# A change to a kernel

A Trainium2 kernel in Tile. Each change is traced through the code before it is run; then its result is given, and at the end why.

## The inputs

From the reference program:

~~~python
D_MODEL = 1024
BATCH = 1
SEQ = 256
DEPTH = 2
N_SUB = 3
HALF_STEP = 0.5
D_FF = 2816
CONV_WIDTH = 4
EPS = 1e-6
LRU_WIDTH = D_MODEL
LRU_HEADS = 8
LRU_BLOCK = LRU_WIDTH // LRU_HEADS
LRU_C = 8.0
SSD_WIDTH = D_MODEL
SSD_HEADDIM = 64
SSD_HEADS = SSD_WIDTH // SSD_HEADDIM
SSD_GROUPS = 2
SSD_STATE = 128
SSD_CHUNK = 128
SSD_CONV_DIM = SSD_WIDTH + 2 * SSD_GROUPS * SSD_STATE
HYB_SPLITS = (LRU_WIDTH, 2 * LRU_WIDTH, 2 * LRU_WIDTH + SSD_WIDTH, 2 * LRU_WIDTH + SSD_WIDTH + SSD_CONV_DIM)
HYB_IN = HYB_SPLITS[-1] + SSD_HEADS
HYB_OUT = LRU_WIDTH + SSD_WIDTH
MLSTM_WIDTH = 2 * D_MODEL
MLSTM_HEADS = 4
MLSTM_HEADDIM = MLSTM_WIDTH // MLSTM_HEADS
MLSTM_QKV_BLOCK = 4
MLSTM_CHUNK = 64
N_EVEN = (DEPTH + 1) // 2
N_ODD = DEPTH // 2
DEPTH_2 = 4
N_MIXERS = 3
BLOCK = 128
ROPE_THETA = 10000.0
NORM_EPS = 1e-6
A_HEADS = 8
A_HEAD_DIM = D_MODEL // (2 * A_HEADS)
A_V_DIM = 2 * A_HEAD_DIM
A_IN = 4 * A_HEADS * A_HEAD_DIM + A_HEADS * A_V_DIM
B_HEADS = 16
C_HEADS = 16
def setup_inputs(seed=0):
    out = dict(first_inputs(seed))
    for name, value in second_inputs(seed + 1).items():
        if name != "x":
            out[name + "_2"] = value
    return out
def setup_inputs(seed=0):
    import zlib
    import numpy as np
    out = dict(_drawn_inputs(seed))
    spreads = {}
    factors = {'lru_ba': 22.84, 'lru_bx': 8.0, 'c_sinks_2': 3.873}
    for name, (base, spread) in spreads.items():
        noise = np.random.default_rng([zlib.crc32(name.encode()), seed]).standard_normal(out[name].shape)
        drawn = base * np.exp(spread * noise) if base else spread * noise
        out[name] = __import__('jax').numpy.asarray(drawn.astype(out[name].dtype))
    for name, factor in factors.items():
        out[name] = (out[name] * factor).astype(out[name].dtype)
    return out
~~~

## The kernel

This version passes the check below. Parts that the changes do not touch are left out, as marked.

~~~python
import contextlib
import math
import numpy as np
import concourse.bacc as bacc
import concourse.bass as bass
import concourse.tile as tile
from concourse import mybir
from concourse.bass_utils import run_bass_kernel_spmd
F32 = mybir.dt.float32
F32R = mybir.dt.float32r
BF16 = mybir.dt.bfloat16
I32 = mybir.dt.int32
AF = mybir.ActivationFunctionType
ALU = mybir.AluOpType
AX = mybir.AxisListType
PSUM = bass.MemoryType.PSUM
P = 128
T = 256
D = 1024
ND = 8
FF = 2816
NF = 22
EPS = 1e-6
NEG = -1.0e30
def _ft(w):
    k, f = w.shape
    return w.reshape(k // P, P, f // P, P).transpose(2, 1, 0, 3).reshape(f // P, P, k)
def _pv(v):
    return v.reshape(-1, P).T
def _vmov(w):
    f = w.shape[1]
    a = w.reshape(2, 4, P, f // 512, 512).transpose(3, 0, 2, 1, 4)
    return a.reshape(f // 512, 2, P, 4 * 512)
def _blockdiag(w):
    n = w.shape[0] // 32
    out = np.zeros((n, 32, 4, 32, 4), w.dtype)
    i = np.arange(32)
    out[:, i, :, i, :] = w.reshape(n, 32, 4, 4).transpose(1, 0, 2, 3)
    return out.reshape(n, P, P)
_CONST_COLS = {}
_VEC_COLS = {}
def _constants():
# ... lines 43 to 57 left out
    parts = {
# ... lines 59 to 61 left out
        "inv": np.tile(inv, 4)[:, None],
# ... lines 63 to 70 left out
    def rep(a):
        a = np.asarray(a).reshape(1, -1)
        return np.broadcast_to(a, (P, a.shape[1]))
    def padc(a):
        out = np.zeros((P, 1), a.dtype)
        out[: a.size, 0] = a
        return out
    def conv(w):
        return w.reshape(4, -1, P).transpose(2, 1, 0).reshape(P, -1)
# ... lines 80 to 111 left out
def layout(z):
# ... lines 113 to 142 left out
    for n, cnt in (("a", 2), ("b", 1)):
        w = z[f"{n}_w_in_2"]
        o[f"{n}qk"] = np.stack([np.concatenate([_ft(w[i][:, :D]), _ft(w[i][:, D:2 * D])], axis=2) for i in range(cnt)])
        o[f"{n}v"] = np.stack([_vmov(w[i][:, 2 * D:]) for i in range(cnt)])
        o[f"{n}out"] = np.stack([_ft(z[f"{n}_w_out_2"][i]) for i in range(cnt)])
    w = z["c_w_in_2"][0]
    k0, k1 = w[:, 1024:1088], w[:, 1088:1152]
    o["cin"] = _ft(np.concatenate([k0, k0, k1, k1, w[:, 1152:], w[:, :1024]], axis=1))
    o["cout"] = _ft(z["c_w_out_2"][0])
    return {k: np.ascontiguousarray(v) for k, v in o.items()}
class Net:
    def __init__(self, nc, tc, a, out, es, dbg=None, stop=99, only2=False):
        self.nc, self.tc, self.a, self.out, self.es = nc, tc, a, out, es
        self.dbg, self.stop, self.nsub, self.only2 = dbg, stop, 0, only2
        self.pieces, self.nload, self.nuse, self.loaded = self.stream(), 0, 0, []
        self.act_prev, self.act_cur = [], []
        pool = lambda n, b, **k: es.enter_context(tc.tile_pool(name=n, bufs=b, **k))
        self.p_raw = pool("raw", 5)
        self.p_w = pool("w", 6)
        self.p_one = pool("one", 1)
        self.p_t = pool("t", 73)
        self.p_e = pool("e", 12)
        self.p_e5 = pool("e5", 3)
        self.p_s = pool("s", 14)
        self.p_s8 = pool("s8", 56)
        self.p_mod = pool("mod", 1)
        self.p_mm = pool("mm", 4, space=PSUM)
        self.p_ax = pool("ax", 4, space=PSUM)
    def t(self, dt=F32, w=T):
        return self.p_t.tile([P, 260], dt, name="t")[:, :w]
    def e(self, w=384, dt=F32):
        return self.p_e.tile([P, 384], dt, name="e")[:, :w]
    def e5(self):
        return self.p_e5.tile([P, 512], F32, name="e5")
    def s(self, w):
        if w <= 8:
            return self.p_s8.tile([P, 8], F32, name="s8")[:, :w]
        return self.p_s.tile([P, 32], F32, name="s")[:, :w]
    def mm_bank(self):
        return self.p_mm.tile([P, 512], F32, name="mm")
    def ax(self):
        return self.p_ax.tile([P, 512], F32, name="ax")
    def order(self, ins):
        for p in self.act_prev:
            self.tc.add_manual_dep(
                ins.ins, p,
                mybir.DependencyInfo(mybir.DependencyClass.NoSync, mybir.DependencyReason.DATA),
                reason="table order")
        self.act_cur.append(ins.ins.name)
    def group(self):
        if self.act_cur:
            self.act_prev, self.act_cur = self.act_cur, []
    def lut(self, *args, **kw):
        self.order(self.nc.scalar.activation(*args, **kw))
    def vec(self, n, i=None, w=1):
        a, b = _VEC_COLS[n]
        return self.vecs[:, a:b] if i is None else self.vecs[:, a + i: a + i + w]
    def con(self, n):
        a, b = _CONST_COLS[n]
        return self.cons[:, a:b]
    def bcast(self, ap, shape):
        return ap.to_broadcast(shape)
    def stream(self):
        a = self.a
        half = lambda t: [t[:, i:min(i + 1024, t.shape[-1])] for i in range(0, t.shape[-1], 1024)]
        out = []
        def ffn(i):
            for f in range(NF):
                out.extend(half(a["fgu"][i, f]))
            rows(a["fdn"][i])
        def rows(w):
            for t in range(w.shape[0]):
                out.extend(half(w[t]))
        for l in range(2):
            ffn(2 * l)
            if l == 0:
                out.append(a["hdt"])
                rows(a["hin"])
                rows(a["hout"])
            else:
                rows(a["mup"])
                rows(a["mdn"])
            ffn(2 * l + 1)
        if self.only2:
            out.clear()
        for i in range(4):
            if i % 3 == 0:
                rows(a["av"][i // 3, 0])
                rows(a["aqk"][i // 3])
                rows(a["av"][i // 3, 1])
                rows(a["aout"][i // 3])
            elif i == 1:
                rows(a["bv"][0, 0])
                rows(a["bqk"][0])
                rows(a["bv"][0, 1])
                rows(a["bout"][0])
            else:
                rows(a["cin"])
                rows(a["cout"])
            ffn(4 + i)
        return out
    def fetch(self):
        if self.nload >= len(self.pieces):
            return
        nc, ap = self.nc, self.pieces[self.nload]
        n = ap.shape[-1]
        raw = self.p_raw.tile([P, 1024], F32, name="raw")
        nc.sync.dma_start(out=raw[:, :n], in_=ap)
        hi = self.p_w.tile([P, 1024], F32R, name="hi")
        nc.scalar.copy(hi[:, :n], raw[:, :n])
        lo = self.p_w.tile([P, 1024], F32R, name="lo")
        nc.vector.tensor_sub(lo[:, :n], raw[:, :n], hi[:, :n].bitcast(F32))
        self.loaded.append((hi, lo))
        self.nload += 1
    def chunk(self, ahead=4):
        while self.nload <= self.nuse + ahead and self.nload < len(self.pieces):
            self.fetch()
        c = self.loaded[self.nuse]
        self.loaded[self.nuse] = None
        self.nuse += 1
        return c
    def mm3(self, ps, st, mv, first, last):
        mm = self.nc.tensor.matmul
        mm(ps, st[0], mv[0], start=first, stop=False, skip_group_check=True)
        mm(ps, st[0], mv[1], start=False, stop=False, skip_group_check=True)
        mm(ps, st[1], mv[0], start=False, stop=last, skip_group_check=True)
    def proj(self, movs, *jobs, m=P):
        n = len(movs)
        for k in range(n):
            c = k * m
            for ps, (hi, lo), first in jobs:
                self.mm3(ps, (hi[:, c:c + m], lo[:, c:c + m]), movs[k], first and k == 0, k == n - 1)
    def split(self, src, scale=None, w=T):
        nc = self.nc
        h, l = self.t(F32R, w), self.t(F32R, w)
        if scale is None:
            nc.scalar.copy(h, src)
            nc.vector.tensor_sub(l, src, h.bitcast(F32))
        else:
            nc.scalar.activation(h, src, AF.Copy, scale=scale)
            nc.vector.scalar_tensor_tensor(out=l, in0=src, scalar=scale, in1=h.bitcast(F32),
                                           op0=ALU.mult, op1=ALU.subtract)
        return h, l
    def rsqrt(self, out, v, n):
        nc = self.nc
        ti = self.p_s8.tile([P, 8], I32, name="s8")[:, :n]
        nc.vector.tensor_scalar(out=ti, in0=v.bitcast(I32), scalar1=1, scalar2=None, op0=ALU.logical_shift_right)
        nc.vector.tensor_scalar(out=out.bitcast(I32), in0=ti, scalar1=-1.0, scalar2=float(0x5F3759DF),
                                op0=ALU.mult, op1=ALU.add)
        self.newton(out, v, n, 3)
    def newton(self, out, v, n, steps):
        nc = self.nc
        tmp = self.s(n)
        for _ in range(steps):
            nc.vector.tensor_tensor(out=tmp, in0=out, in1=out, op=ALU.mult)
            nc.vector.scalar_tensor_tensor(out=tmp, in0=tmp, scalar=-0.5, in1=v, op0=ALU.mult, op1=ALU.mult)
            nc.vector.scalar_tensor_tensor(out=out, in0=tmp, scalar=1.5, in1=out, op0=ALU.add, op1=ALU.mult)
# ... lines 300 to 314 left out
    def sq_add(self, acc, src):
        nc = self.nc
        if acc is None:
            acc = self.t()
            nc.scalar.activation(acc, src, AF.Square)
        else:
            q = self.t()
            nc.scalar.activation(q, src, AF.Square)
            nc.vector.tensor_add(acc, acc, q)
        return acc
    def ssq_tok(self, accs):
        ps = self.ax()
        for i, acc in enumerate(accs):
            for b in range(2):
                self.nc.tensor.matmul(ps[:, b:b + 1], acc[:, b * P:(b + 1) * P], self.con("ones")[:, 0:1],
                                      start=(b == 0 and i == 0), stop=(i == len(accs) - 1), skip_group_check=True)
        return ps[:, 0:2]
    def rstd_tok(self, accs, n, table=False):
        nc = self.nc
        ps = self.ssq_tok(accs)
# ... lines 335 to 344 left out
    def bc_tok(self, r, both=False):
        nc = self.nc
        ps = self.ax()
        for b in range(2):
            nc.tensor.matmul(ps[:, b * P:(b + 1) * P], r[:, b:b + 1].to_broadcast([P, P]), self.con("ident"),
                             start=(b == 0), stop=True, skip_group_check=True)
        R = self.t()
        nc.scalar.copy(R, ps[:, :T])
        return (ps[:, :T], R) if both else R
    def setup(self):
        nc, a = self.nc, self.a
        nv, ncn = a["vec"].shape[1], a["consts"].shape[1]
        self.vecs = self.p_one.tile([P, nv], F32, name="vecs")
        self.cons = self.p_one.tile([P, ncn], F32, name="cons")
        self.xt = self.p_one.tile([P, ND, T], F32, name="xt")
        self.hh = self.p_one.tile([P, ND, 258], F32R, name="hh")
        self.hl = self.p_one.tile([P, ND, 258], F32R, name="hl")
        self.cact = self.p_one.tile([P, D], F32, name="cact")
        nc.sync.dma_start(out=self.cact, in_=a["cb"])
        nc.scalar.activation(self.cact, self.cact, AF.Silu)
        self.eps = self.p_one.tile([P, 1], F32, name="eps")
        nc.vector.memset(self.eps, EPS)
        self.identb = self.p_one.tile([P, P], BF16, name="identb")
        self.maskb = self.p_one.tile([P, 5 * P], BF16, name="maskb")
        mo = lambda i, w=1: self.maskb[:, i * P:(i + w) * P]
        self.m_st, self.m_qkx, self.m_qk, self.m_qkb = mo(0), mo(1), mo(2), mo(2, 3)
    def setup_rest(self):
        nc, a = self.nc, self.a
        nc.sync.dma_start(out=self.xt, in_=a["x"])
        nc.sync.dma_start(out=self.vecs, in_=a["vec"])
        nc.sync.dma_start(out=self.cons, in_=a["consts"])
    def setup_masks(self):
        nc = self.nc
        nc.vector.tensor_copy(self.identb, self.con("ident"))
        for o, n in ((0, 512), (512, 128)):
            m = self.e5()
            nc.sync.dma_start(out=m[:, :n], in_=self.a["masks"][:, o:o + n])
            nc.vector.tensor_copy(self.maskb[:, o:o + n], m[:, :n])
    def ada_begin(self):
        self.mods = [self.p_mod.tile([P, 24], F32, name=f"mod{i}") for i in range(6)]
        order = list(range(8, 16)) + list(range(8)) + list(range(16, 24))
        self.ada_list = [(i, t) for i in range(6) for t in order]
        self.nada = 0
    def ada(self, cnt):
        nc = self.nc
        for _ in range(cnt):
            if self.nada >= len(self.ada_list):
                return
            i, t = self.ada_list[self.nada]
            raw = self.p_raw.tile([P, 1024], F32, name="raw")
            nc.sync.dma_start(out=raw, in_=self.a["ada"][i // 3, (i % 3) * 24 + t])
            nc.vector.scalar_tensor_tensor(out=raw, in0=raw, scalar=1.0, in1=self.cact, op0=ALU.mult, op1=ALU.mult,
                                           accum_out=self.mods[i][:, t:t + 1])
            self.nada += 1
    def ada_to(self, n):
        self.ada(n - self.nada)
    def ada_shift_scale(self, i):
        nc, m = self.nc, self.mods[i]
        b = self.vec("ada_b")[:, i * 24: i * 24 + 24]
        sh = self.p_mod.tile([P, ND, 2], F32, name=f"sh{i}")
        G = self.p_mod.tile([P, ND], F32, name=f"G{i}")
        nc.vector.tensor_add(G, m[:, 8:16], b[:, 8:16])
        g = self.vec("norm_g")[:, i * 8:i * 8 + 8]
        nc.vector.scalar_tensor_tensor(out=G, in0=G, scalar=1.0, in1=g, op0=ALU.add, op1=ALU.mult)
        nc.vector.memset(sh, 0.0)
        nc.vector.tensor_add(sh[:, :, 0], m[:, 0:8], b[:, 0:8])
        return G, sh
    def ada_gate(self, i, half):
        nc, m = self.nc, self.mods[i]
        b = self.vec("ada_b")[:, i * 24 + 16: i * 24 + 24]
        gt = self.p_mod.tile([P, ND], F32, name=f"gt{i}")
        nc.vector.tensor_add(gt, m[:, 16:24], b)
        nc.vector.tensor_scalar(out=gt, in0=gt, scalar1=half, scalar2=half, op0=ALU.mult, op1=ALU.add)
        return gt
# ... lines 419 to 433 left out
    def x_stats(self):
        acc = None
        for d in range(ND):
            acc = self.sq_add(acc, self.xt[:, d, :])
        return acc
    def dump(self):
        self.nsub += 1
        if self.dbg is not None:
            self.nc.sync.dma_start(out=self.dbg[self.nsub - 1], in_=self.xt)
    def col(self, ps):
        c = self.s(1)
        self.nc.vector.tensor_copy(c, ps[:, T:T + 1])
        return c
# ... lines 447 to 468 left out
    def down(self, movs, ahead=4):
        py = self.mm_bank()[:, :T]
        for k in range(len(movs)):
            if k % 8 == 0:
                hi, lo = self.chunk(ahead)
            c = (k % 8) * P
            self.mm3(py, (hi[:, c:c + P], lo[:, c:c + P]), movs[k], k == 0, k == len(movs) - 1)
        return py
    def down1(self, movs, gate, side):
        for d in range(ND):
            py = self.down(movs)
            x = self.xt[:, d, :]
            self.nc.vector.scalar_tensor_tensor(out=x, in0=py, scalar=gate[:, d:d + 1], in1=x,
                                                op0=ALU.mult, op1=ALU.add)
            side(1 if d % 2 else 2)
    def conv(self, ps, R, wname, bname, i, func):
        nc = self.nc
        c = self.col(ps)
        pad = self.p_t.tile([P, 260], F32, name="t")
# ... lines 488 to 499 left out
    def evict(self, ps, R):
        c = self.col(ps)
        y = self.t()
        self.nc.vector.tensor_mul(y, ps[:, :T], R())
        return y, c
    def tr(self, dst, src):
        n = src.shape[0]
        self.nc.tensor.transpose(dst, src, self.con("ident")[:n, :n])
    def pair1(self, h, m=P):
        ch = [self.chunk(), self.chunk()]
        pb = [self.mm_bank(), self.mm_bank()]
        for p, c in zip(pb, ch):
            self.proj(h, (p[:, :258], c, True))
        return pb
# ... lines 514 to 516 left out
        mm = nc.tensor.matmul
        self.group()
        ch = self.chunk()
        ps = self.mm_bank()
# ... lines 521 to 527 left out
        pt = self.ax()
# ... lines 529 to 582 left out
        xs = xb[4:]
# ... lines 584 to 601 left out
        def states(i):
            py = self.ax()
            xt = xtok[i]
            for c in range(2):
                o, ex = 64 * c, heads.pop(2 * i + c)
                mm(py[o:o + 64, 0:T], xt[:, o:o + 64], ex[:, 0:T], start=True, stop=False, skip_group_check=True)
                mm(py[o:o + 64, P:T], xt[:, P + o:P + o + 64], ex[:, T:384], start=False, stop=True,
                   skip_group_check=True)
            y = xs[i]
            nc.vector.scalar_tensor_tensor(out=y, in0=y, scalar=self.vec("ssd_d", i), in1=py[:, :T],
                                           op0=ALU.mult, op1=ALU.add)
            yss.append(y)
# ... lines 614 to 648 left out
        def recur(n):
            al, th, om = self.t(), rr[n], self.t()
            self.lut(al, rr[n], AF.Exp, scale=spl[:, n:n + 1])
            self.lut(th, rr[n], AF.Tanh, scale=spl[:, n:n + 1])
            nc.scalar.activation(om, al, AF.Square)
            nc.vector.scalar_tensor_tensor(out=om, in0=om, scalar=1.0, in1=th, op0=ALU.add, op1=ALU.mult)
            lru.append((al, om))
# ... lines 656 to 701 left out
    def mlstm(self, h, R):
        nc, a = self.nc, self.a
        ident, ones = self.con("ident"), self.con("ones")
        mm = nc.tensor.matmul
# ... lines 706 to 708 left out
        for src, dst, fresh in ((0, 0, True), (1, 0, False), (2, 1, True)):
            wg = self.e5()
            nc.sync.dma_start(out=wg, in_=a["mwg"][src])
            wg = wg.rearrange("p (n o g) -> p n o g", n=16, o=4)
            for o in range(4):
                out = wcs[dst] if fresh and o == 0 else tmp
                nc.vector.tensor_mul(out, wg[:, :, o, :], wc[:, src, :, o].unsqueeze(2).to_broadcast([P, 16, 8]))
                if not (fresh and o == 0):
                    nc.vector.tensor_add(wcs[dst], wcs[dst], tmp)
        self.group()
        xc, q, k, v, xms = [], [], [], [], []
        pg = self.ax()
        def heads_in(n):
            x, xm = xc[n], xms[n]
            wv, wqk = self.t(w=128), self.t()
            nc.sync.dma_start(out=wv, in_=a["mv"][n])
            nc.sync.dma_start(out=wqk, in_=a["mqk"][n])
            pv = self.ax()
            for b in range(2):
                mm(pv[:, b * P:(b + 1) * P], xm[:, b * P:(b + 1) * P], wv, start=(b == 0), stop=True,
                   skip_group_check=True)
            vt = self.t()
            nc.scalar.copy(vt, pv[:, 0:T])
            v.append(vt)
            mm(pg[:8, :T], wcs[1][:, n, :], xm, start=(n == 0), stop=False, skip_group_check=True)
            pq = self.ax()
            mm(pq[:, 0:T], wqk[:, 0:P], x, start=True, stop=True, skip_group_check=True)
            mm(pq[:, T:2 * T], wqk[:, P:T], x, start=False, stop=True, skip_group_check=True)
            mm(pg[:8, :T], wcs[0][:, n, :], x, start=False, stop=(n == 15), skip_group_check=True)
            qt, kt = self.t(), self.t()
            nc.scalar.copy(qt, pq[:, 0:T])
            nc.scalar.activation(kt, pq[:, T:2 * T], AF.Copy, scale=float(np.float32(512.0 ** -0.5)))
            q.append(qt)
            k.append(kt)
        for i in range(0, 16, 2):
# ... lines 744 to 747 left out
            for j in range(2):
                x, pad = self.conv(pbs[j], R, "m_cw", "m_cb", i + j, AF.Silu)
                xc.append(x)
                xms.append(pad[:, 3:259])
        sz = []
        def z_pair():
            for p in self.pair1(h):
                sz.append(self.evict(p, R))
# ... lines 756 to 760 left out
        pt = self.ax()
# ... lines 762 to 795 left out
        def weights(hd):
# ... lines 797 to 803 left out
            W = self.e()
# ... lines 805 to 812 left out
        def values(hd):
            W = Ws[hd]
            pd = self.ax()
            nums = []
            for b in range(2):
                lhs = [(W[:, 0:P], 0)] if b == 0 else [(W[:, P:T], 0), (W[:, T:384], 1)]
                pn = self.ax()
                for i, (w, sb) in enumerate(lhs):
                    for c in range(4):
                        mm(pn[:, c * P:(c + 1) * P], w, v[4 * hd + c][:, sb * P:(sb + 1) * P], start=(i == 0 and c == 0),
                           stop=(i == len(lhs) - 1), skip_group_check=True)
                    mm(pd[:, b:b + 1], w, ones[:, 0:1], start=(b == 0 and i == 0), stop=(i == len(lhs) - 1),
                       skip_group_check=True)
                st, mv = self.s(6), self.s(2)
                nc.vector.bn_stats(out=st, in_=pn[:, :512])
                nc.vector.bn_aggr(out=mv, in_=st)
                dv, r = self.s(2), self.s(1)
                nc.vector.tensor_copy(dv[:, 0:1], pd[:, b:b + 1])
                nc.vector.scalar_tensor_tensor(out=dv[:, 1:2], in0=dv[:, 0:1], scalar=-1.0, in1=dv[:, 0:1],
                                               op0=ALU.mult, op1=ALU.max)
                nc.vector.tensor_tensor(out=dv[:, 1:2], in0=dv[:, 1:2], in1=ecol[:, 8 + b * 4 + hd:9 + b * 4 + hd],
                                        op=ALU.max)
                nc.vector.tensor_mul(dv[:, 1:2], dv[:, 1:2], dv[:, 1:2])
                nc.vector.scalar_tensor_tensor(out=dv[:, 0:1], in0=dv[:, 1:2], scalar=EPS, in1=mv[:, 1:2],
                                               op0=ALU.mult, op1=ALU.add)
                self.rsqrt(r, dv[:, 0:1], 1)
                nm = self.s(1)
                nc.vector.scalar_tensor_tensor(out=nm, in0=mv[:, 0:1], scalar=-1.0, in1=r, op0=ALU.mult, op1=ALU.mult)
                hn = self.e5()
                nc.scalar.activation(hn, pn[:, :512], AF.Identity, scale=r, bias=nm)
                nums.append(hn)
            return nums
# ... lines 845 to 859 left out
        def finish(i):
            zt, c = sz[i]
            self.lut(zt, zt, AF.Silu, bias=c)
            nc.vector.tensor_mul(hts[i], hts[i], zt)
            movs.append(self.split(hts[i]))
# ... lines 865 to 892 left out
    def block1(self):
# ... lines 894 to 898 left out
        for i in range(6):
# ... lines 900 to 903 left out
            R = self.lazy_R()
# ... lines 905 to 915 left out
    def lazy_R(self, table=False):
        box = []
        def get():
            if not box:
                r = self.rstd_tok([self.x_stats()], D, table)
                box.append((r, self.bc_tok(r)))
            return box[0][1]
        get.tok = lambda: (get(), box[0][0])[1]
        get()
        return get
    def rope_setup(self):
# ... lines 927 to 938 left out
        for tab, q in ((self.sin, 0.0), (self.cos, 0.25)):
# ... lines 940 to 948 left out
            lim = 3.1415925
            nc.vector.tensor_scalar(out=tab, in0=tab, scalar1=-lim, scalar2=lim, op0=ALU.max, op1=ALU.min)
            self.lut(tab, tab, AF.Sin)
        lr = self.e5()
        nc.sync.dma_start(out=lr, in_=self.a["alam"])
        lp = lr.rearrange("p (i j k) -> p i j k", i=2, j=4)
        self.nlam = self.p_one.tile([P, 2], F32, name="nlam")
# ... lines 956 to 963 left out
        self.asub = self.p_one.tile([P, 2], F32, name="asub")
        for i in range(2):
            init = 0.8 - 0.6 * math.exp(-0.3 * (0, 3)[i])
            nc.vector.tensor_sub(self.nlam[:, i:i + 1], ex[:, 2 * i + 1:2 * i + 2], ex[:, 2 * i:2 * i + 1])
            nc.vector.tensor_scalar(out=self.nlam[:, i:i + 1], in0=self.nlam[:, i:i + 1], scalar1=-init, scalar2=None,
                                    op0=ALU.add)
            nc.vector.tensor_scalar(out=self.asub[:, i:i + 1], in0=self.vec("a_sub", i), scalar1=1.0 - init,
                                    scalar2=None, op0=ALU.mult)
    def v_tok(self, h, R):
        nc = self.nc
        pv = [self.mm_bank(), self.mm_bank()]
        for k in range(8):
            if k % 2 == 0:
                hi, lo = self.chunk()
            o = (k % 2) * 512
            for b in range(2):
                st = (h[k][0][:, b * P:(b + 1) * P], h[k][1][:, b * P:(b + 1) * P])
                self.mm3(pv[b], st, (hi[:, o:o + 512], lo[:, o:o + 512]), k == 0, k == 7)
        r = R.tok()
        v = [self.t() for _ in range(4)]
        for b in range(2):
            for j in range(4):
                nc.scalar.activation(v[j][:, b * P:(b + 1) * P], pv[b][:, j * P:(j + 1) * P], AF.Copy,
                                     scale=r[:, b:b + 1])
        return v
    def pair2(self, h):
        ch = [self.chunk(), self.chunk()]
        ps = self.mm_bank()
        self.proj(h, (ps[:, :T], ch[0], True))
        self.proj(h, (ps[:, T:], ch[1], False))
        return ps
    def run(self, n, *stages):
        for t in range(n + max(d for d, _ in stages)):
            for d, f in reversed(stages):
                if 0 <= t - d < n:
                    f(t - d)
    def rope(self, ps, Ct, St):
        nc = self.nc
        n = ps.shape[-1] // T
        pr = self.mm_bank()
        xs = []
        for j in range(n):
            x = self.t()
            nc.scalar.copy(x, ps[:, j * T:(j + 1) * T])
            nc.tensor.matmul(pr[:, j * T:(j + 1) * T], self.con("perm"), x, start=(j == 0), stop=True,
                             skip_group_check=True)
            xs.append(x)
        for j, x in enumerate(xs):
            y = self.t()
            nc.vector.tensor_mul(y, pr[:, j * T:(j + 1) * T], St)
            nc.vector.tensor_mul(x, x, Ct)
            nc.vector.tensor_add(x, x, y)
        return xs
    def rope_tabs(self, R):
        Ct, St = self.t(), self.t()
        self.nc.vector.tensor_mul(Ct, self.cos, R)
        self.nc.vector.tensor_mul(St, self.sin, R)
        return Ct, St
    def scores_qk(self, q, k, rows, band):
        mm = self.nc.tensor.matmul
        ps = self.ax()
        mm(ps[:, 0:P], q[rows, 0:P], k[rows, 0:P], start=True, stop=False, skip_group_check=True)
        mm(ps[:, P:384], q[rows, P:T], k[rows, 0:T], start=False, stop=False, skip_group_check=True)
        if band:
            mm(ps[:, 0:384], self.identb, self.m_qkb, start=False, stop=True, skip_group_check=True)
        else:
            m = self.m_qk if band is False else self.m_qkx
            mm(ps[:, 0:P], self.identb, m, start=False, stop=True, skip_group_check=True)
            mm(ps[:, T:384], self.identb, m, start=False, stop=True, skip_group_check=True)
        return ps
    def row_max(self, ps):
        nc = self.nc
        m = self.s(2)
        nc.vector.tensor_reduce(out=m[:, 0:1], in_=ps[:, 0:P], op=ALU.max, axis=AX.X)
        nc.vector.tensor_reduce(out=m[:, 1:2], in_=ps[:, P:384], op=ALU.max, axis=AX.X)
        return m
    BL = (slice(0, P), slice(P, 384))
    def tr_weights(self, w):
        pt = self.ax()
        for o in range(3):
            self.tr(pt[:, o * P:(o + 1) * P], w[:, o * P:(o + 1) * P])
        wT = self.e()
        self.nc.scalar.copy(wT, pt[:, :384])
        return wT
    def diff_attn(self, inst, h, R):
        nc = self.nc
        mm = nc.tensor.matmul
        v = self.v_tok(h, R)
        Ct, St = self.rope_tabs(R())
        movs, qk, ws, os_ = [], {}, {}, {}
        def proj(hd):
            qk[hd] = self.rope(self.pair2(h), Ct, St)
            if hd == 7:
                v.extend(self.v_tok(h, R))
        def scores(hd):
            q, k = qk.pop(hd)
            sums = self.s(4)
            ee = []
            for c in range(2):
                rows = slice(64 * c, 64 * c + 64)
                ps = self.scores_qk(q, k, rows, False)
                m = self.row_max(ps)
                nm = self.s(2)
                nc.vector.tensor_scalar(out=nm, in0=m, scalar1=-0.125, scalar2=None, op0=ALU.mult)
                e = self.e()
                for b in range(2):
                    self.lut(e[:, self.BL[b]], ps[:, self.BL[b]], AF.Exp, bias=nm[:, b:b + 1], scale=0.125,
                             accum_out=sums[:, 2 * c + b:2 * c + b + 1])
                ee.append(e)
            rec = self.s(4)
            nc.vector.reciprocal(rec, sums)
            nc.vector.tensor_scalar(out=rec[:, 2:4], in0=rec[:, 2:4], scalar1=self.nlam[:, inst:inst + 1],
                                    scalar2=None, op0=ALU.mult)
            w = ee[0]
            for b in range(2):
                sl = self.BL[b]
                nc.scalar.activation(ee[1][:, sl], ee[1][:, sl], AF.Copy, scale=rec[:, 2 + b:3 + b])
                nc.vector.scalar_tensor_tensor(out=w[:, sl], in0=w[:, sl], scalar=rec[:, b:b + 1], in1=ee[1][:, sl],
                                               op0=ALU.mult, op1=ALU.add)
            ws[hd] = w
        def turn(hd):
            ws[hd] = self.tr_weights(ws[hd])
        def values(hd):
            wT = ws.pop(hd)
            po = self.ax()
            mm(po[:, 0:P], wT[:, 0:P], v[hd][:, 0:P], start=True, stop=True, skip_group_check=True)
            mm(po[:, P:T], wT[:, P:T], v[hd][:, 0:P], start=False, stop=False, skip_group_check=True)
            mm(po[:, P:T], wT[:, T:384], v[hd][:, P:T], start=False, stop=True, skip_group_check=True)
            ss, vr, ro = self.s(2), self.s(2), self.s(2)
            o = self.t()
            for b in range(2):
                sl = slice(b * P, (b + 1) * P)
                nc.scalar.activation(o[:, sl], po[:, sl], AF.Square, accum_out=ss[:, b:b + 1])
            nc.vector.tensor_scalar(out=vr, in0=ss, scalar1=1.0 / P, scalar2=EPS, op0=ALU.mult, op1=ALU.add)
            self.rsqrt(ro, vr, 2)
            for b in range(2):
                sl = slice(b * P, (b + 1) * P)
                nc.scalar.activation(o[:, sl], po[:, sl], AF.Copy, scale=ro[:, b:b + 1])
            os_[hd] = o
        def done(hd):
            o = os_.pop(hd)
            pt = self.ax()
            for b in range(2):
                self.tr(pt[:, b * P:(b + 1) * P], o[:, b * P:(b + 1) * P])
            movs.append(self.split(pt[:, :T], scale=self.asub[:, inst:inst + 1]))
        self.run(8, (0, proj), (1, scores), (2, turn), (4, values), (5, done))
        return movs
    def stick(self, h, R):
        nc = self.nc
        mm = nc.tensor.matmul
        v = self.v_tok(h, R)
        R8 = self.t()
        nc.vector.tensor_scalar(out=R8, in0=R(), scalar1=0.125, scalar2=None, op0=ALU.mult)
        one = self.con("ones")[:, 0:1].to_broadcast([P, T])
        movs, qk, ws = [], {}, {}
        def proj(i):
            qk[i] = []
            ps = self.pair2(h)
            for j in range(2):
                x = self.t()
                nc.vector.tensor_mul(x, ps[:, j * T:(j + 1) * T], R() if j else R8)
                qk[i].append(x)
            if i == 7:
                v.extend(self.v_tok(h, R))
        def sticks(i):
            q, k = qk.pop(i)
            ws[i] = []
            for c in range(2):
                ps = self.scores_qk(q, k, slice(64 * c, 64 * c + 64), None)
                be, om = self.e(), self.e()
                self.lut(om, ps[:, :384], AF.Sigmoid, scale=-1.0)
                self.lut(be, ps[:, :384], AF.Sigmoid)
                for sl in self.BL:
                    a, b = sl.start, sl.stop - 1
                    E = self.t(w=b - a)
                    nc.vector.tensor_tensor_scan(E[:, ::-1], om[:, a + 1:b + 1][:, ::-1], one[:, :b - a], 1.0,
                                                 op0=ALU.mult, op1=ALU.mult)
                    nc.vector.tensor_mul(be[:, a:b], be[:, a:b], E)
                ws[i].append(be)
        def turn(i):
            ws[i] = [self.tr_weights(w) for w in ws[i]]
        def values(i):
            po = self.ax()
            for c in range(2):
                rows = slice(64 * c, 64 * c + 64)
                wT = ws[i][c]
                mm(po[rows, 0:T], v[i][:, 64 * c:64 * c + 64], wT[:, 0:T], start=True, stop=False, skip_group_check=True)
                mm(po[rows, P:T], v[i][:, P + 64 * c:P + 64 * c + 64], wT[:, T:384], start=False, stop=True,
                   skip_group_check=True)
            movs.append(self.split(po[:, :T]))
        self.run(8, (0, proj), (1, sticks), (2, turn), (4, values))
        return movs
    def window(self, h, R):
        nc = self.nc
        mm = nc.tensor.matmul
        ch = [self.chunk() for _ in range(3)]
        pb = [self.mm_bank() for _ in range(3)]
        self.proj(h, *[(p[:, :T], c, True) for p, c in zip(pb, ch)])
        Ct, St = self.rope_tabs(R())
        kd = [self.rope(p[:, :T], Ct, St)[0] for p in pb[:2]]
        x = self.t()
        nc.vector.tensor_mul(x, pb[2][:, :T], R())
        pt = self.ax()
        for b in range(2):
            self.tr(pt[:, b * P:(b + 1) * P], x[:, b * P:(b + 1) * P])
        vt = self.t()
        nc.scalar.copy(vt, pt[:, :T])
        movs, qs, ws = [], {}, {}
        def proj(i):
            ps = self.mm_bank()
            self.proj(h, (ps[:, :T], self.chunk(), True))
            qs[i] = self.rope(ps[:, :T], Ct, St)[0]
        def scores(i):
            q = qs.pop(i)
            ws[i] = []
            for c in range(2):
                hd = 2 * i + c
                ps = self.scores_qk(q, kd[hd // 8], slice(64 * c, 64 * c + 64), True)
                m = self.row_max(ps)
                sk = self.vec("sink", hd)
                nm, es, sums = self.s(2), self.s(2), self.s(2)
                nc.vector.scalar_tensor_tensor(out=nm, in0=m, scalar=0.125, in1=sk.to_broadcast([P, 2]),
                                               op0=ALU.mult, op1=ALU.max)
                nc.vector.tensor_scalar(out=nm, in0=nm, scalar1=-1.0, scalar2=None, op0=ALU.mult)
                e = self.e()
                for b in range(2):
                    self.lut(e[:, self.BL[b]], ps[:, self.BL[b]], AF.Exp, bias=nm[:, b:b + 1], scale=0.125,
                             accum_out=sums[:, b:b + 1])
                self.lut(es, nm, AF.Exp, bias=sk)
                nc.vector.tensor_add(sums, sums, es)
                nc.vector.reciprocal(sums, sums)
                for b in range(2):
                    nc.vector.tensor_scalar(out=e[:, self.BL[b]], in0=e[:, self.BL[b]], scalar1=sums[:, b:b + 1],
                                            scalar2=None, op0=ALU.mult)
                ws[i].append(e)
        def turn(i):
            ws[i] = [self.tr_weights(w) for w in ws[i]]
        def values(i):
            po = self.ax()
            for c in range(2):
                vo = 64 * ((2 * i + c) // 8)
                rows = slice(64 * c, 64 * c + 64)
                wT = ws[i][c]
                mm(po[rows, 0:T], vt[:, vo:vo + 64], wT[:, 0:T], start=True, stop=False, skip_group_check=True)
                mm(po[rows, P:T], vt[:, P + vo:P + vo + 64], wT[:, T:384], start=False, stop=True,
                   skip_group_check=True)
            movs.append(self.split(po[:, :T]))
        self.run(8, (0, proj), (1, scores), (2, turn), (3, values))
        return movs
    def ffn_up2(self, h, R):
        nc = self.nc
        hid = []
        for f0 in range(0, NF, 2):
            if f0 == 0:
                ch = [self.chunk() for _ in range(4)]
                ps = [self.mm_bank(), self.mm_bank()]
                self.proj(h, *[(ps[j // 2][:, (j % 2) * T:(j % 2 + 1) * T], ch[j], j % 2 == 0) for j in range(4)])
            for j in range(2):
                if f0 == 0:
                    p = ps[j]
                else:
                    p = self.mm_bank()
                    self.proj(h, (p[:, :T], self.chunk(), True))
                    self.proj(h, (p[:, T:], self.chunk(), False))
                gu = self.e5()
                nc.vector.tensor_mul(gu.rearrange("p (a b) -> p a b", a=2), p.rearrange("p (a b) -> p a b", a=2),
                                     R().unsqueeze(1).to_broadcast([P, 2, T]))
                g, u = gu[:, :T], gu[:, T:]
                self.lut(g, g, AF.Silu)
                nc.vector.tensor_mul(u, u, g)
                hid.append(self.split(u))
        return hid
# ... lines 1236 to 1249 left out
        R0, R = self.bc_tok(self.rstd_tok([acc, last], D, True), True)
        def upd(d):
            x = self.xt[:, d, :]
            nc.vector.tensor_mul(ys[d], ys[d], R if d else R0)
            nc.vector.tensor_add(x, x, ys[d])
        return upd
    def block2(self, upd):
        for i in range(4):
# ... lines 1258 to 1263 left out
            R = self.lazy_R(True)
# ... lines 1265 to 1276 left out
            R = self.lazy_R(True)
# ... lines 1278 to 1283 left out
    def final_norm(self):
        R = self.bc_tok(self.rstd_tok([self.x_stats()], D))
        def upd(d):
            x = self.xt[:, d, :]
            self.nc.vector.scalar_tensor_tensor(out=x, in0=x, scalar=self.vec("final_g", d), in1=R,
                                                op0=ALU.mult, op1=ALU.mult)
        return upd
# ... lines 1291 to 1307 left out
def kernel(**inputs):
    arrays = layout(inputs)
    nc = bacc.Bacc("TRN2", target_bir_lowering=False, num_devices=1)
    a = {n: nc.dram_tensor(n, v.shape, mybir.dt.from_np(v.dtype), kind="ExternalInput").ap() for n, v in arrays.items()}
    out = nc.dram_tensor("out_0_dram", (P, ND, T), F32, kind="ExternalOutput").ap()
    with tile.TileContext(nc) as tc:
        build(nc, tc, a, out)
    r = run_bass_kernel_spmd(nc, [arrays], core_ids=[0])
    y = r.results[0]["out_0_dram"]
    return np.ascontiguousarray(y.transpose(1, 0, 2).reshape(D, T).T)[None]
~~~

## The check

Each version is built for the chip and then run in the instruction-level simulator with its race detector on. The run must end, and the outputs must be finite and agree with the reference within bounds. A version can fail by a data race, a semaphore race, a deadlock, NaN or inf, wrong values, a read of memory that it has not written, or a refusal by the build. The simulator fills memory that was never written with NaN and refuses most reads of bytes that still belong to an earlier tile. Tile gives a tile its slot at its first write; tiles of one tag take their slots in the order in which the code first writes them, while other ready work may be reordered; a deadlock over slots is found when the kernel is built.

## Change 1, to the kernel above

~~~diff
--- before.py
+++ after.py
@@ -151,18 +151,20 @@
     o["cout"] = _ft(z["c_w_out_2"][0])
     return {k: np.ascontiguousarray(v) for k, v in o.items()}
 class Net:
+    RAW = 5
     def __init__(self, nc, tc, a, out, es, dbg=None, stop=99, only2=False):
         self.nc, self.tc, self.a, self.out, self.es = nc, tc, a, out, es
         self.dbg, self.stop, self.nsub, self.only2 = dbg, stop, 0, only2
-        self.pieces, self.nload, self.nuse, self.loaded = self.stream(), 0, 0, []
+        self.pieces, self.ndma, self.nload, self.nuse, self.raws, self.loaded = self.stream(), 0, 0, 0, [], []
         self.act_prev, self.act_cur = [], []
         pool = lambda n, b, **k: es.enter_context(tc.tile_pool(name=n, bufs=b, **k))
-        self.p_raw = pool("raw", 5)
+        self.p_raw = pool("raw", self.RAW)
         self.p_w = pool("w", 6)
         self.p_one = pool("one", 1)
-        self.p_t = pool("t", 73)
+        self.p_t = pool("t", 66)
         self.p_e = pool("e", 12)
         self.p_e5 = pool("e5", 3)
+        self.p_v = pool("v", 4)
         self.p_s = pool("s", 14)
         self.p_s8 = pool("s8", 56)
         self.p_mod = pool("mod", 1)
@@ -241,19 +243,27 @@
                 rows(a["cout"])
             ffn(4 + i)
         return out
+    def dma(self):
+        if self.ndma < len(self.pieces):
+            ap = self.pieces[self.ndma]
+            raw = self.p_raw.tile([P, 1024], F32, name="raw")
+            self.nc.sync.dma_start(out=raw[:, :ap.shape[-1]], in_=ap)
+            self.raws.append(raw)
+            self.ndma += 1
     def fetch(self):
-        if self.nload >= len(self.pieces):
-            return
-        nc, ap = self.nc, self.pieces[self.nload]
-        n = ap.shape[-1]
-        raw = self.p_raw.tile([P, 1024], F32, name="raw")
-        nc.sync.dma_start(out=raw[:, :n], in_=ap)
+        while self.ndma <= self.nload:
+            self.dma()
+        nc = self.nc
+        raw, n = self.raws[self.nload], self.pieces[self.nload].shape[-1]
+        self.raws[self.nload] = None
         hi = self.p_w.tile([P, 1024], F32R, name="hi")
         nc.scalar.copy(hi[:, :n], raw[:, :n])
         lo = self.p_w.tile([P, 1024], F32R, name="lo")
         nc.vector.tensor_sub(lo[:, :n], raw[:, :n], hi[:, :n].bitcast(F32))
         self.loaded.append((hi, lo))
         self.nload += 1
+        while self.ndma < min(self.nload + self.RAW - 1, len(self.pieces)):
+            self.dma()
     def chunk(self, ahead=4):
         while self.nload <= self.nuse + ahead and self.nload < len(self.pieces):
             self.fetch()
@@ -716,7 +726,7 @@
                 if not (fresh and o == 0):
                     nc.vector.tensor_add(wcs[dst], wcs[dst], tmp)
         self.group()
-        xc, q, k, v, xms = [], [], [], [], []
+        xc, q, k, v, xms, vp = [], [], [], [], [], []
         pg = self.ax()
         def heads_in(n):
             x, xm = xc[n], xms[n]
@@ -727,7 +737,12 @@
             for b in range(2):
                 mm(pv[:, b * P:(b + 1) * P], xm[:, b * P:(b + 1) * P], wv, start=(b == 0), stop=True,
                    skip_group_check=True)
-            vt = self.t()
+            if n < 8:
+                if n % 2 == 0:
+                    vp.append(self.p_v.tile([P, 512], F32, name="v"))
+                vt = vp[-1][:, n % 2 * T:(n % 2 + 1) * T]
+            else:
+                vt = self.t()
             nc.scalar.copy(vt, pv[:, 0:T])
             v.append(vt)
             mm(pg[:8, :T], wcs[1][:, n, :], xm, start=(n == 0), stop=False, skip_group_check=True)
@@ -969,7 +984,7 @@
                                     op0=ALU.add)
             nc.vector.tensor_scalar(out=self.asub[:, i:i + 1], in0=self.vec("a_sub", i), scalar1=1.0 - init,
                                     scalar2=None, op0=ALU.mult)
-    def v_tok(self, h, R):
+    def v_tok(self, h):
         nc = self.nc
         pv = [self.mm_bank(), self.mm_bank()]
         for k in range(8):
@@ -979,13 +994,12 @@
             for b in range(2):
                 st = (h[k][0][:, b * P:(b + 1) * P], h[k][1][:, b * P:(b + 1) * P])
                 self.mm3(pv[b], st, (hi[:, o:o + 512], lo[:, o:o + 512]), k == 0, k == 7)
-        r = R.tok()
-        v = [self.t() for _ in range(4)]
+        out = []
         for b in range(2):
-            for j in range(4):
-                nc.scalar.activation(v[j][:, b * P:(b + 1) * P], pv[b][:, j * P:(j + 1) * P], AF.Copy,
-                                     scale=r[:, b:b + 1])
-        return v
+            v = self.p_v.tile([P, 512], F32, name="v")
+            nc.scalar.copy(v, pv[b])
+            out.append(v)
+        return out
     def pair2(self, h):
         ch = [self.chunk(), self.chunk()]
         ps = self.mm_bank()
@@ -997,17 +1011,19 @@
             for d, f in reversed(stages):
                 if 0 <= t - d < n:
                     f(t - d)
-    def rope(self, ps, Ct, St):
-        nc = self.nc
-        n = ps.shape[-1] // T
+    def bank_copy(self, ps):
+        xs = []
+        for j in range(ps.shape[-1] // T):
+            x = self.t()
+            self.nc.scalar.copy(x, ps[:, j * T:(j + 1) * T])
+            xs.append(x)
+        return xs
+    def rope(self, xs, Ct, St):
+        nc = self.nc
         pr = self.mm_bank()
-        xs = []
-        for j in range(n):
-            x = self.t()
-            nc.scalar.copy(x, ps[:, j * T:(j + 1) * T])
+        for j, x in enumerate(xs):
             nc.tensor.matmul(pr[:, j * T:(j + 1) * T], self.con("perm"), x, start=(j == 0), stop=True,
                              skip_group_check=True)
-            xs.append(x)
         for j, x in enumerate(xs):
             y = self.t()
             nc.vector.tensor_mul(y, pr[:, j * T:(j + 1) * T], St)
@@ -1038,23 +1054,29 @@
         nc.vector.tensor_reduce(out=m[:, 1:2], in_=ps[:, P:384], op=ALU.max, axis=AX.X)
         return m
     BL = (slice(0, P), slice(P, 384))
-    def tr_weights(self, w):
+    def tr_weights(self, w, r=None):
         pt = self.ax()
         for o in range(3):
             self.tr(pt[:, o * P:(o + 1) * P], w[:, o * P:(o + 1) * P])
         wT = self.e()
-        self.nc.scalar.copy(wT, pt[:, :384])
+        if r is None:
+            self.nc.scalar.copy(wT, pt[:, :384])
+        else:
+            self.nc.scalar.activation(wT[:, :T], pt[:, :T], AF.Copy, scale=r[:, 0:1])
+            self.nc.scalar.activation(wT[:, T:], pt[:, T:384], AF.Copy, scale=r[:, 1:2])
         return wT
     def diff_attn(self, inst, h, R):
         nc = self.nc
         mm = nc.tensor.matmul
-        v = self.v_tok(h, R)
+        vs = [self.v_tok(h)]
         Ct, St = self.rope_tabs(R())
         movs, qk, ws, os_ = [], {}, {}, {}
         def proj(hd):
-            qk[hd] = self.rope(self.pair2(h), Ct, St)
+            qk[hd] = self.bank_copy(self.pair2(h))
             if hd == 7:
-                v.extend(self.v_tok(h, R))
+                vs.append(self.v_tok(h))
+        def rotate(hd):
+            self.rope(qk[hd], Ct, St)
         def scores(hd):
             q, k = qk.pop(hd)
             sums = self.s(4)
@@ -1082,13 +1104,14 @@
                                                op0=ALU.mult, op1=ALU.add)
             ws[hd] = w
         def turn(hd):
-            ws[hd] = self.tr_weights(ws[hd])
+            ws[hd] = self.tr_weights(ws[hd], R.tok())
         def values(hd):
             wT = ws.pop(hd)
             po = self.ax()
-            mm(po[:, 0:P], wT[:, 0:P], v[hd][:, 0:P], start=True, stop=True, skip_group_check=True)
-            mm(po[:, P:T], wT[:, P:T], v[hd][:, 0:P], start=False, stop=False, skip_group_check=True)
-            mm(po[:, P:T], wT[:, T:384], v[hd][:, P:T], start=False, stop=True, skip_group_check=True)
+            va, vb = [x[:, hd % 4 * P:(hd % 4 + 1) * P] for x in vs[hd // 4]]
+            mm(po[:, 0:P], wT[:, 0:P], va, start=True, stop=True, skip_group_check=True)
+            mm(po[:, P:T], wT[:, P:T], va, start=False, stop=False, skip_group_check=True)
+            mm(po[:, P:T], wT[:, T:384], vb, start=False, stop=True, skip_group_check=True)
             ss, vr, ro = self.s(2), self.s(2), self.s(2)
             o = self.t()
             for b in range(2):
@@ -1106,12 +1129,12 @@
             for b in range(2):
                 self.tr(pt[:, b * P:(b + 1) * P], o[:, b * P:(b + 1) * P])
             movs.append(self.split(pt[:, :T], scale=self.asub[:, inst:inst + 1]))
-        self.run(8, (0, proj), (1, scores), (2, turn), (4, values), (5, done))
+        self.run(8, (0, proj), (1, rotate), (2, scores), (3, turn), (4, values), (5, done))
         return movs
     def stick(self, h, R):
         nc = self.nc
         mm = nc.tensor.matmul
-        v = self.v_tok(h, R)
+        vs = [self.v_tok(h)]
         R8 = self.t()
         nc.vector.tensor_scalar(out=R8, in0=R(), scalar1=0.125, scalar2=None, op0=ALU.mult)
         one = self.con("ones")[:, 0:1].to_broadcast([P, T])
@@ -1124,7 +1147,7 @@
                 nc.vector.tensor_mul(x, ps[:, j * T:(j + 1) * T], R() if j else R8)
                 qk[i].append(x)
             if i == 7:
-                v.extend(self.v_tok(h, R))
+                vs.append(self.v_tok(h))
         def sticks(i):
             q, k = qk.pop(i)
             ws[i] = []
@@ -1141,15 +1164,16 @@
                     nc.vector.tensor_mul(be[:, a:b], be[:, a:b], E)
                 ws[i].append(be)
         def turn(i):
-            ws[i] = [self.tr_weights(w) for w in ws[i]]
+            ws[i] = [self.tr_weights(w, R.tok()) for w in ws[i]]
         def values(i):
             po = self.ax()
             for c in range(2):
                 rows = slice(64 * c, 64 * c + 64)
                 wT = ws[i][c]
-                mm(po[rows, 0:T], v[i][:, 64 * c:64 * c + 64], wT[:, 0:T], start=True, stop=False, skip_group_check=True)
-                mm(po[rows, P:T], v[i][:, P + 64 * c:P + 64 * c + 64], wT[:, T:384], start=False, stop=True,
-                   skip_group_check=True)
+                o = i % 4 * P + 64 * c
+                va, vb = [x[:, o:o + 64] for x in vs[i // 4]]
+                mm(po[rows, 0:T], va, wT[:, 0:T], start=True, stop=False, skip_group_check=True)
+                mm(po[rows, P:T], vb, wT[:, T:384], start=False, stop=True, skip_group_check=True)
             movs.append(self.split(po[:, :T]))
         self.run(8, (0, proj), (1, sticks), (2, turn), (4, values))
         return movs
@@ -1160,7 +1184,7 @@
         pb = [self.mm_bank() for _ in range(3)]
         self.proj(h, *[(p[:, :T], c, True) for p, c in zip(pb, ch)])
         Ct, St = self.rope_tabs(R())
-        kd = [self.rope(p[:, :T], Ct, St)[0] for p in pb[:2]]
+        kd = self.rope([self.bank_copy(p[:, :T])[0] for p in pb[:2]], Ct, St)
         x = self.t()
         nc.vector.tensor_mul(x, pb[2][:, :T], R())
         pt = self.ax()
@@ -1172,9 +1196,11 @@
         def proj(i):
             ps = self.mm_bank()
             self.proj(h, (ps[:, :T], self.chunk(), True))
-            qs[i] = self.rope(ps[:, :T], Ct, St)[0]
+            qs[i] = self.bank_copy(ps[:, :T])
+        def rotate(i):
+            self.rope(qs[i], Ct, St)
         def scores(i):
-            q = qs.pop(i)
+            q = qs.pop(i)[0]
             ws[i] = []
             for c in range(2):
                 hd = 2 * i + c
@@ -1208,7 +1234,7 @@
                 mm(po[rows, P:T], vt[:, P + vo:P + vo + 64], wT[:, T:384], start=False, stop=True,
                    skip_group_check=True)
             movs.append(self.split(po[:, :T]))
-        self.run(8, (0, proj), (1, scores), (2, turn), (3, values))
+        self.run(8, (0, proj), (1, rotate), (2, scores), (3, turn), (4, values))
         return movs
     def ffn_up2(self, h, R):
         nc = self.nc
~~~

### Trace

1. The diff, hunk by hunk.
- `Net`: `RAW = 5`, new `ndma` and `raws`; pool `t` goes 73 to 66; new pool `v` has 4 slots of 2048 B.
- `dma`/`fetch`: weight DMAs are issued up to four pieces ahead of the hi/lo split; tag `raw`, also used by `ada`.
- `mlstm`: v tiles 0 to 7 go two to a `v` tile.
- `v_tok`: drops R, copies each `mm` bank into a `v` tile.
- `bank_copy`/`rope`: the PSUM copy is separated from the rotation.
- `tr_weights`: optional row scale `r`.
- `diff_attn`, `stick`, `window`: new v indexing, scaled turn, new `rotate` stage.

2. Space. `t` loses 7 × 1056 = 7392 B (1040 B padded to a multiple of 32) and `v` adds 8192 B, so growth is 800 B per partition. The widths of `vecs` and `cons` come from `_vectors` and `_constants`, both partly left out, so no total can be formed; growth is small.

3. Does the read-ahead index correctly? First `fetch`: `ndma <= nload` is 0 <= 0, so piece 0 is requested; it is split, `nload` becomes 1, and the last loop runs to `ndma` = 5, pieces 1 to 4. A middle fetch of piece 100 finds `ndma` = 104, reads `raws[100]`, sets `nload` = 101 and requests piece 104. Near the end `min(..., len(self.pieces))` stops it. `raws` gets one append per `ndma`, so `raws[nload]` is that piece, and n uses the same `shape[-1]` as the DMA. Written width equals read width, so a short piece exposes no unwritten bytes.

4. The removed guard: at `nload == len(pieces)`, `while self.ndma <= self.nload: self.dma()` would spin, as `dma` then does nothing. The printed caller, `chunk`, has `self.nload < len(self.pieces)`. Whether `build` calls `fetch` directly is left out; a call there at startup would be far from the end.

5. Can `raw` deadlock with `ada` sharing it? After each fetch, `ndma - nload` is 4, so four raw tiles await readers that come later in the code. An `ada` tile takes the fifth slot; its only reader is its own `scalar_tensor_tensor`, which frees it without any later weight piece. The next `ada` then takes that slot. In the next fetch the split comes before `dma()`, leaving three awaited plus one new. So every raw write can be served by releases from earlier code, provided the splits can go on.

6. Can the splits stall? `hi` and `lo` have 6 slots each. `ffn_up2` calls `chunk` four times before any matmul, so pieces 0 to 7 of that group are wanted and 6 and 7 wait for the release of 0 and 1. Their raws are held, and further requests 8 to 11 follow in tag order: six wanted, five slots, so 11 waits for raw 6. The release of hi 0 needs the matmuls in `proj`, which read ch 0 to 3 and h, all written without raw 6 or later. Those matmuls proceed, hi 6 is written, raw 6 is freed. `window` with three chunks wants 7 pairs and unwinds alike. The chain ends at matmuls, with no cycle. `ffn_up1` is left out, but any `ada` queued behind such raws is read by nothing those matmuls need unless h was built from it, and h must exist before `proj` names it.

7. Is the smaller `t` enough? In `mlstm`, q, k, v take 48 tiles and `xc` up to 16; now v takes 8 of them, so demand drops by 8 against a loss of 7. `ffn_up2` holds 22 pairs = 44, plus R and residual tiles. `diff_attn` ends with 16 `movs` tiles, two heads of q and k (4), o tiles, R, Ct, St: well under 66, and 8 v tiles fewer than before. The hybrid block's full list of live tiles is partly left out, so its peak cannot be counted; this stays open.

8. Pool `v`. `mlstm` writes 4 tiles, last read in `values(1)`. Each `diff_attn` or `stick` writes 2 at the start and 2 after `proj(7)`: exactly 4. The next user's first writes wait for earlier `values` reads, all before it in the code. In `mlstm`, n = 0 takes columns 0:256 and n = 1 takes 256:512 of one tile; n = 7 takes the second half of tile 3. Readers slice `sb * P` within that 256-wide view, so every byte read was copied from `pv[:, 0:T]`.

9. v indexing. `pv[b]` holds four heads of 128 columns for token block b. Head 5 reads `vs[1]`, columns 128:256 of both blocks, what `v[5]` held unscaled. In `stick`, i = 5, c = 1 gives o = 192, matching. Is `vs[1]` present in time? `values(4)` runs at t = 8, `proj(7)` at t = 7; `values(3)` at t = 7 uses `vs[0]`. Closed.

10. Does the moved scale match? Score columns 0:P are query block 0 against key block 0, P:T query 1 against key 0, T:384 query 1 against key 1. After the transpose the partition is the key token, so key block 0 covers `wT[:, :T]`, scaled by `r[:, 0:1]`, and key block 1 covers `wT[:, T:]`, scaled by `r[:, 1:2]`. This is the row factor formerly on v, and the product is the same up to rounding. The norms of q and k still come through Ct, St and R8, and for k in `stick` through `R()`. The Trainium skill's ScalarE page allows a [128,1] pointer scale and PSUM reads.

11. `r` now lives until `turn(7)`, longer than before. It is probably an `s8` tile (`rstd_tok` is partly left out). Slots come from a free pool, so one held tile costs one of 56; per head about 11 small tiles are made and quickly released.

12. `rope` now works in place on `xs`. `rotate(hd)` at t = hd+1 precedes `scores(hd)` at hd+2, which pops the same list. The perm matmul reads x before `tensor_mul(x, x, Ct)`, an ordering Tile tracks. In `window`, both k tiles share one `pr` bank: j = 0 starts and clears the bank's bits, j = 1 without start finds clear bits in columns T:2T and overwrites, as the PSUM page of the Trainium skill states. `kd` is a list of two, and `qs.pop(i)[0]` takes the tile.

13. PSUM slots and `e`. `window` holds three `mm` banks; both copies precede `pr`, which takes the fourth; `pb[2]` is read afterwards without needing another. `v_tok` frees its banks with plain copies. In `diff_attn`, weights wait one turn fewer between `turn` and `values`, and `window` keeps its spacing, so `e` demand does not rise.

14. Weighing. No wrong index, unwritten read or cycle follows from the printed lines. The riskiest access is the read-ahead raw beside `ada`, closed by `self.nload + self.RAW - 1`, which leaves the fifth slot; the open remainder is the `t` peak in unseen hybrid lines. The forecast is a pass.

Verdict before the run: it passes the check (chance of passing: 83 in 100).

### Result

The version passed the check.

## Why change 1 passed

A near version deadlocked:

~~~text
DeadlockException: Deadlock detected!
Tile t_11690 (needed by I-11692, InstActivation from kernel.py::741) is waiting for a slot of tag 't' (without tag= or offset=, a tile's tag is its name) of pool 't' (bufs=66); all of that tag's slots are held by t_10597, t_10700, t_10713, t_10788, t_10795, t_10796, t_10806, t_10813, t_10814, t_10824, t_10837, t_10912, t_10919, t_10920, t_10930, t_10937, t_10938, t_10948, t_10961, t_11036, t_11043, t_11044, t_11054, t_11061, t_11062, t_11072, t_11085, t_11160, t_11167, t_11168, t_11178, t_11185, t_11186, t_11196, t_11209, t_11284, t_11291, t_11292, t_11302, t_11309, t_11310, t_11320, t_11333,  [cut]
[cut]
~~~

From that version to this one (the hunks that bear on the fault; 3 others are left out):

~~~diff
--- before.py
+++ after.py
@@ -718,5 +727,5 @@
                     nc.vector.tensor_add(wcs[dst], wcs[dst], tmp)
         self.group()
-        xc, q, k, v, xms = [], [], [], [], []
+        xc, q, k, v, xms, vp = [], [], [], [], [], []
         pg = self.ax()
         def heads_in(n):
@@ -729,5 +738,10 @@
                 mm(pv[:, b * P:(b + 1) * P], xm[:, b * P:(b + 1) * P], wv, start=(b == 0), stop=True,
                    skip_group_check=True)
-            vt = self.t()
+            if n < 8:
+                if n % 2 == 0:
+                    vp.append(self.p_v.tile([P, 512], F32, name="v"))
+                vt = vp[-1][:, n % 2 * T:(n % 2 + 1) * T]
+            else:
+                vt = self.t()
             nc.scalar.copy(vt, pv[:, 0:T])
             v.append(vt)
~~~

The easiest place to break is pool `t`, cut from 73 to 66 slots, at its peak in `mlstm`. There `q` and `k` keep 16 tiles each and `xc` up to 16. With `v` also in `t`, that makes up to 64 before `R`, the conv pads, `wv`, `wqk` and temporaries. Now `if n < 8:` sends the 128-wide blocks 0 to 7 (heads 0 and 1 of four, as `v[4 * hd + c]` shows) into four two-block `v` tiles, so `t` loses 8 long-lived tiles against 7 removed slots.

The near version also has `bufs=66`, but its `heads_in` still has `vt = self.t()` for every `n`. Its message names an `InstActivation` waiting for a slot of tag `t`. Counting its lines from the hunk offsets, `kernel.py::741` is likely the `kt` activation. The holders printed repeat in groups of eight, one group per pair of blocks `n`, which fits two each of `x`, `v`, `q`, `k`. The `v` tiles live on to `values`, and `x`, `q` and `k` presumably to lines left out, so they cannot release slots for this write. The list is cut, so the last holders are not known.

The rule that fits the message: a first write with all slots of its tag held until later code that cannot run before that write is a deadlock. The original was protected by `pool("t", 73)`. By the nine-line offset between the two versions, the near version probably also lacks the `raw` read-ahead, but the printed part of its message names only `t`.

On a chip. No chip run of this version is shown, and a pass in the simulator leaves that open.

The trace in hindsight. Step 7 decided it: in `mlstm`, demand on `t` falls by 8 while the pool falls by 7, exactly the margin that the near version lacked. Step 14 ranked the `raw` read-ahead as riskiest, whereas the near run shows the `mlstm` peak to be the tight place. The pass settles the open `t` peak in the hybrid block (step 7), the space total (step 2), a possible direct `fetch` from `build` (step 4), and, for this build, the `raw` and `ada` sharing in steps 5 and 6. Steps 2, 4, 6, 7 and 11 rested partly on left-out lines; step 11 guessed the tile kind of `r`.

To carry over. When a Tile pool is shrunk because one user moved its tiles to a new pool, count the long-lived tiles of every other user of that tag at its own peak, and check that they and the temporaries beside them fit in the slots that remain.
